# A change to a kernel

A Trainium2 kernel in raw Bass. Each change is traced through the code before it is run; then its result is given, and at the end why.

## The inputs

From the reference program:

~~~python
D_MODEL = 1024
BATCH = 1
SEQ = 512
DEPTH = 1
HEAD_DIM = 64
N_ATTN_HEADS = 8
ATTN_WIDTH = N_ATTN_HEADS * HEAD_DIM
N_SGU_GROUPS = 8
SGU_GROUP_DIM = 64
SGU_WIDTH = N_SGU_GROUPS * SGU_GROUP_DIM
MIX_WIDTH = ATTN_WIDTH + SGU_WIDTH
IN_WIDTH = 3 * ATTN_WIDTH + 2 * SGU_WIDTH
DILATION_PATTERNS = ((128, 1), (512, 4), (2048, 16))
SGU_CHUNK = 128
ROPE_THETA = 500000.0
ROT_DIM = HEAD_DIM // 4
N_GROUPS = 4
EXPERTS_PER_GROUP = 8
TOP_K = 2
EXPERT_FF = 256
LN_EPS = 1e-5
NEG_INF = -1e30
DEEPNORM_ALPHA = (2 * DEPTH) ** 0.25
DEEPNORM_BETA = (8 * DEPTH) ** -0.25
DEPTH_2 = 2
GRID_W = 64
CTX_LEN = 256
N_EVEN = (DEPTH_2 + 1) // 2
N_ODD = DEPTH_2 // 2
EPS = 1e-6
ROPE_BASE = 10000.0
CHUNK = 128
Q_BLOCK = 128
RET_HEADS = 8
RET_DK = 64
RET_DV = 64
RET_WIDTH = RET_HEADS * RET_DV
SSD_HEADS = 8
SSD_HEADDIM = 64
SSD_INNER = SSD_HEADS * SSD_HEADDIM
SSD_GROUPS = 2
SSD_STATE = 128
SSD_CONV = 5
CONV_CH = SSD_INNER + 2 * SSD_GROUPS * SSD_STATE
MLA_HEADS = 16
def setup_inputs(seed=0):
    out = dict(first_inputs(seed))
    for name, value in second_inputs(seed + 1).items():
        if name != "x":
            out[name + "_2"] = value
    return out
def setup_inputs(seed=0):
    import zlib
    import numpy as np
    out = dict(_drawn_inputs(seed))
    spreads = {}
    factors = {'sgu_ln_b': 7.937,
     'b_group': 8.0,
     'b_expert': 8.0,
     'ssd_conv_b_2': 6.224,
     'ssd_d_2': 8.0,
     'ssd_norm_w_2': 8.0,
     'ret_gn_w_2': 8.0,
     'mla_q_norm_w_2': 8.0,
     'mla_kv_norm_w_2': 8.0,
     'final_norm_w_2': 2.79}
    for name, (base, spread) in spreads.items():
        noise = np.random.default_rng([zlib.crc32(name.encode()), seed]).standard_normal(out[name].shape)
        drawn = base * np.exp(spread * noise) if base else spread * noise
        out[name] = jnp.asarray(drawn.astype(out[name].dtype))
    for name, factor in factors.items():
        out[name] = (out[name] * factor).astype(out[name].dtype)
    return out
~~~

## The kernel

This version passes the check below. Parts that the changes do not touch are left out, as marked.

~~~python
from contextlib import ExitStack
import numpy as np
import concourse.bass as bass
from concourse import mybir
P = 128
F32 = mybir.dt.float32
F32R = mybir.dt.float32r
I32 = mybir.dt.int32
U32 = mybir.dt.uint32
NTILE = 39
ALU = mybir.AluOpType
ACT = mybir.ActivationFunctionType
AX = mybir.AxisListType.X
S, CTX, D = 512, 256, 1024
# ... lines 15 to 18 left out
EPS1, EPS2 = 1e-5, 1e-6
# ... lines 20 to 22 left out
def constants():
# ... lines 24 to 36 left out
    half = i // 64
# ... lines 38 to 50 left out
class Queue:
    def __init__(self, sem):
        self.sem, self.n, self.items = sem, 0, []
    def __call__(self, f, *after):
        self.n += 1
        self.items.append((f, after, self.sem, 1))
        return (self.sem, self.n)
    def group(self, fs, *after):
        for k, f in enumerate(fs):
            last = k == len(fs) - 1
            self.items.append((f, after if k == 0 else (), self.sem if last else None, 1))
        self.n += 1
        return (self.sem, self.n)
    def dma(self, f, sem, *after):
        self.items.append((f, after, sem, 16))
    def now(self):
        return (self.sem, self.n)
# ... lines 68 to 80 left out
        for f, after, sem, by in self.items:
# ... lines 82 to 97 left out
class Line:
# ... lines 99 to 108 left out
    def flush(self):
        for _ in self.stages:
            self.push(None)
class Counter:
    def __init__(self, sem):
        self.sem, self.n = sem, 0
    def next(self):
        self.n += 16
        return (self.sem, self.n)
def program(nc, A, out, upto=99):
    ctx = ExitStack()
    with ctx:
        def sb(name, cols, dt=F32):
            return ctx.enter_context(nc.sbuf_tensor(name, [P, cols], dt))
# ... lines 123 to 128 stand in the diff
        cT = sb("cT", 16)
        gate = sb("gate", 2 * D)
        sm = sb("sm", 292)
        with ExitStack() as same:
            ring = [same.enter_context(nc.sbuf_tensor(f"ring{i}", [P, 4096], F32)) for i in range(RING)]
        ring_r = [sb(f"rest{i}", 4096, F32R) for i in range(RING)]
        PS = ctx.enter_context(nc.psum_tensor("PS", [P, 4096], F32))
        era = ExitStack()
        ctx.callback(era.close)
        def new_era():
            era.close()
            def tensor(name, cols, dt=F32):
                return era.enter_context(nc.sbuf_tensor(name, [P, cols], dt))
# ... lines 142 to 154 left out
        era0 = mixer_tensors("0")
        AT, MIX, R, X = (era0[n] for n in ("AT", "MIX", "R", "X"))
# ... lines 157 to 160 left out
        ident, ones, iot = C["ident"], C["ones"], C["iot"]
        pe, act, dve, sp, pool = (Queue(sem(n)) for n in ("s_pe", "s_act", "s_dve", "s_sp", "s_pool"))
        ring_sem = [Counter(sem(f"s_w{i}")) for i in range(RING)]
        half_sem = [Counter(sem(f"s_wh{i}")) for i in range(2 * RING)]
        load_sem = Counter(sem("s_ld"))
        out_sem = Counter(sem("s_out"))
        bank_free = [[] for _ in range(8)]
        released = [0] * 8
        state = {"released": 0, "w": 0}
        def bank(n=1):
            i = min((max(released[k:k + n]), k) for k in range(9 - n)
                    if all(bank_free[q] is not None for q in range(k, k + n)))[1]
            after = [bank_free[i + k] for k in range(n)]
            for k in range(n):
                bank_free[i + k] = None
            return i, after
        def release(i, tok, n=1):
            for k in range(n):
                bank_free[i + k] = [tok]
                state["released"] += 1
                released[i + k] = state["released"]
        def bk(i, n=512, at=0):
            return PS[:, 512 * i + at:512 * i + at + n]
        w_free = [[] for _ in range(RING)]
        def weights(parts):
            i = state["w"] % RING
            state["w"] += 1
            at, views = 0, []
            after, w_free[i] = w_free[i], None
            assert after is not None, "weights still in use"
            for src in parts:
                k, n = src.shape[0] // P, src.shape[1]
                dst = ring[i][:, at:at + k * n].rearrange("p (k n) -> p k n", k=k)
                tok = ring_sem[i].next()
                sp.dma(lambda e, d=dst, s=src: e.dma_start(d, s.rearrange("(k p) n -> p k n", p=P)),
                       ring_sem[i].sem, after)
                views.append(dst)
                at += k * n
            return i, views, tok
        def spent(i, tok):
# ... lines 201 to 207 stand in the diff
            cut = lambda a: a.rearrange("p (k n) -> p k n", k=8)
            def fetch(u):
                j = u % 4
                at = slice(2048 * (j % 2), 2048 * (j % 2) + 2048)
                slot = (first + j // 2) % RING
                tok = half_sem[j].next()
                sp.dma(lambda e: e.dma_start(cut(ring[slot][:, at]), srcs[u].rearrange("(k p) n -> p k n", p=P)),
                       half_sem[j].sem, half_free[j])
                loaded.append((ring[slot][:, at], ring_r[slot][:, at], tok))
            def split(u):
                raw, rest, tok = loaded[u]
                hi = era0["HI"][:, 2048 * (u % 2):2048 * (u % 2) + 2048]
                t1 = copy_a(hi, raw, tok, hi_free[u % 2])
                t2 = low_part(rest, raw, hi, t1)
                parts.append((cut(hi), cut(rest), [t1, t2]))
            def done(u):
                def release_(tok):
                    half_free[u % 4] = [tok]
                    hi_free[u % 2] = [tok]
                return release_
            for u in range(min(3, len(srcs))):
                fetch(u)
            split(0)
            for u in range(len(srcs)):
                if u + 1 < len(srcs):
                    split(u + 1)
                yield (*parts[u], done(u))
                if u + 3 < len(srcs):
                    fetch(u + 3)
            for i in range(RING):
                w_free[(first + i) % RING] = [half_free[2 * i], half_free[2 * i + 1]]
            state["w"] = first + (len(srcs) - 1) % 4 // 2 + 1
        def three(ws, xs):
            terms = []
            for (wh, wl), (xh, xl) in zip(ws, xs):
                terms += [(wh, xh), (wh, xl), (wl, xh)]
            return terms
        def load(dst, src, *after, slow=False):
            tok = load_sem.next()
            sp.dma(lambda e: e.dma_start(dst, src, allow_slow_non_contiguous=slow), load_sem.sem, *after)
# ... lines 248 to 250 left out
        def all_done():
            return [pe.now(), act.now(), dve.now()]
        later = Later()
        def copy_a(dst, src, *after, scale=None):
            if scale is None:
                return act(lambda e: e.copy(dst, src), *after)
            return act(lambda e: e.mul(dst, src, scale), *after)
        def func(dst, src, f, *after, **kw):
            return act(lambda e: e.activation(dst, src, f, **kw), *after)
# ... lines 260 to 263 left out
        def tt(dst, a, b, op, *after):
            return dve(lambda e: e.tensor_tensor(dst, a, b, op), *after)
        def ts(dst, a, s1, s2, op0, op1, *after):
            if op1 is None:
                return dve(lambda e: e.tensor_scalar(dst, a, s1, None, op0), *after)
            return dve(lambda e: e.tensor_scalar(dst, a, s1, s2, op0, op1), *after)
        def stt(dst, a, s, b, op0, op1, *after):
            return dve(lambda e: e.scalar_tensor_tensor(dst, a, s, b, op0, op1), *after)
        def red(dst, a, op, *after, neg=False):
            return dve(lambda e: e.tensor_reduce(dst, a, AX, op, negate=neg), *after)
        def recip(dst, a, *after):
            return dve(lambda e: e.reciprocal(dst, a), *after)
        def mms(terms, *after):
            return pe.group([lambda e, t=t: e.matmul(t[0], t[1], t[2], start=t[3], stop=t[4]) for t in terms],
                            *after)
        def acc(o_, pairs):
            n = len(pairs)
            return [(o_, l, r, k == 0, k == n - 1) for k, (l, r) in enumerate(pairs)]
# ... lines 282 to 284 left out
        def bc(ap, n):
            return ap.unsqueeze(2).to_broadcast([P, ap.shape[1], n])
# ... lines 287 to 299 left out
        hl = H[:, 0:4 * D].rearrange("p (t d) -> p t d", t=4)
        t_in = load(hl, A["x"][0].rearrange("(t p) d -> p t d", p=P))
        sem2 = Counter(sem("s_ld2"))
        sp.counters = [load_sem, sem2, out_sem]
        def load2(dst, src, *after, slow=False):
            tok = sem2.next()
            sp.dma(lambda e: e.dma_start(dst, src, allow_slow_non_contiguous=slow), sem2.sem, *after)
            return tok
        sem3 = Counter(sem("s_ld3"))
        sp.counters.append(sem3)
        def load_p(dst, src, *after):
            tok = sem3.next()
            pool.dma(lambda e: e.dma_start(dst, src), sem3.sem, *after)
            return tok
        adav = [ada[:, 96 * l:96 * l + 96].rearrange("p (c s) -> p c s", s=2) for l in range(2)]
        t_c = func(cond, cond, ACT.Silu, t_in)
        i, fr = bank()
# ... lines 317 to 355 left out
        xH, xL = (era0[n][:, a:a + 4096].rearrange("p (k t) -> p k t", k=8) for n, a in (("ATr", 0), ("MIXr", 2048)))
# ... lines 357 to 360 left out
        def to_T(dst, src_tiles, nk, *after):
            last = []
            for k in range(nk):
                for t0 in range(0, len(src_tiles), 4):
                    tl = src_tiles[t0:t0 + 4]
# ... lines 366 to 368 left out
                    t = evac(dst[:, k, 128 * t0:128 * (t0 + len(tl))], bk(i, 128 * len(tl)), t)
# ... lines 370 to 372 left out
        tx = []
        for k in range(8):
            i, fr = bank()
            t = turns([(bk(i, 128, 128 * j), hl[:, j, 128 * k:128 * k + 128]) for j in range(4)], fr, t_in)
            t1 = copy_a(xH[:, k, :], bk(i), t)
# ... lines 378 to 384 stand in the diff
        t_pos = load2(posi, A["positions"][0].rearrange("(t p) -> p t", p=P), d0, slow=True)
        lnc = X[:, 4096:6144].rearrange("p (t s) -> p t s", t=4)
        t_lnc = load2(X[:, 4096:6144], A["lnc"], d0)
# ... lines 388 to 412 left out
        t_s = func(sin1, rr, ACT.Sin, t)
# ... lines 414 to 426 left out
        def proj(w, tw, aT, nk, n, tiles, *after, col=0, n0=0):
            for t in tiles:
                i, fr = bank()
                tok = mms(acc(bk(i, n), [(aT[:, k, 128 * t:128 * t + 128], w[:, k, n0:n0 + n]) for k in range(nk)]),
                          tw, fr, *after)
                yield t, i, tok
# ... lines 433 to 439 left out
        def rope(x, heads, width, r0, half, cs, sn, u, v, *after):
            xv = x.rearrange("p (h d) -> p h d", d=width)[:, :, r0:r0 + 2 * half]
            xr = xv.rearrange("p h (a f) -> p h a f", a=2)
            uu = u[:, 0:heads * 2 * half].rearrange("p (h a f) -> p h a f", a=2, f=half)
            vv = v[:, 0:heads * 2 * half].rearrange("p (h a f) -> p h a f", a=2, f=half)
            shape = [P, heads, 2, half]
            t1 = tt(uu, xr, cs.unsqueeze(1).unsqueeze(1).to_broadcast(shape), ALU.mult, *after)
            t2 = tt(vv, xr, sn.unsqueeze(1).unsqueeze(1).to_broadcast(shape), ALU.mult, *after)
            tt(xr[:, :, 0, :], uu[:, :, 0, :], vv[:, :, 1, :], ALU.subtract, t1, t2)
            return tt(xr[:, :, 1, :], uu[:, :, 1, :], vv[:, :, 0, :], ALU.add, t1, t2)
        ra, rb = X[:, 192:320], X[:, 320:448]
        def turn_head(x, tr, dst, half, t):
            i, fr = bank()
            tp = turns([(bk(i, 128, 128 * b), x[:, 128 * b:128 * b + 128]) for b in range(2)], tr, fr)
# ... lines 454 to 480 stand in the diff
                tr = rope(x, 4, 64, 0, 8, cos1[:, 8 * t:8 * t + 8], sin1[:, 8 * t:8 * t + 8], ra, rb,
                          tok2, t_rope1, dve.now())
                later.push(turn_head, x, tr, dst, half, t)
            unit_ = next(w_units)
# ... lines 485 to 488 left out
        def layer_norm(x, n, g, b, eps, *after):
# ... lines 490 to 495 left out
            t = func(rstd, rstd, ACT.Sqrt, t)
            t = recip(rstd, rstd, t)
            t = ts(x, x, mean_var[:, 0:1], rstd, ALU.subtract, ALU.mult, t)
# ... lines 499 to 501 left out
        def sgu(t, t_vn):
            i, fr = bank()
            tz = mms([(bk(i, 64, 64 * g), wspT[:, g, :], vst[:, t, 64 * g:64 * g + 64], True, True)
                      for g in range(8)], t_vn, t_wspT, fr)
            z = tmp[2 + t % 2]
            tz = tt(z.rearrange("p (g d) -> p g d", g=8), bk(i).rearrange("p (g d) -> p g d", g=8), bc(bsp, 64),
# ... lines 508 to 514 stand in the diff
        for g0 in (0, 4):
            i, fr = bank()
            t = turns([(bk(i, 128, 128 * j), wsp[:, g0 + j, :]) for j in range(4)], t_m, fr)
            t_wsp = evac(wspT[:, g0:g0 + 4, :], bk(i).rearrange("p (g t) -> p g t", g=4), t)
            release(i, t_wsp)
            t_wspT = [t_wsp] if g0 == 0 else t_wspT + [t_wsp]
        bsp = X[:, 640:648]
        i, fr = bank()
# ... lines 523 to 529 stand in the diff
            later.push(sgu, t, t_vn)
        later.flush()
        for _ in w_units:
            pass
        d1 = all_done()
        units = [(h, t) for h in range(8) for t in range(4)]
# ... lines 536 to 538 left out
        for n in range(len(units) + 3):
            if n < len(units):
                h, t = units[n]
# ... lines 542 to 590 left out
        def add1(t, c, i, tok):
            hv = hl[:, t, 512 * c:512 * c + 512]
# ... lines 593 to 597 left out
        h1_sem = Counter(sem("s_h1"))
        sp.counters.append(h1_sem)
# ... lines 600 to 616 left out
        def add_norm1(t, c, i, tok):
            tok = add1(t, c, i, tok)
            if c == 1:
                later.flush()
                t_h1 = layer_norm(hl[:, t, :], 1024, lnr[:, 0:1024], lnr[:, 1024:2048], EPS1, tok, t_ln)
                h1_at = h1_sem.next()
                pool.dma(lambda e: e.dma_start(h1d[128 * t:128 * t + 128, :], hl[:, t, :]), h1_sem.sem, t_h1)
# ... lines 624 to 641 left out
        wd_sem = [Counter(sem(f"s_wd{j}")) for j in range(3)]
        hg_sem = [Counter(sem(f"s_hg{j}")) for j in range(3)]
        yo_sem = [Counter(sem(f"s_yo{j}")) for j in range(2)]
# ... lines 645 to 650 left out
        third_sem, third_free = Counter(sem("s_w3")), [[]]
        def fetch_up(j, *after):
# ... lines 653 to 657 left out
            if j % 3 == 0:
                halves_ = [h.rearrange("p (k n) -> p k n", k=4) for h in third]
                third_sem.next()
                tok = third_sem.next()
                sp.dma(lambda e: first_part(e, halves_[0], 0), third_sem.sem, third_free[0], t_ej, d4, *after)
# ... lines 663 to 665 left out
            else:
                i = j % 3 - 1
                dst = ring[i][:, :].rearrange("p (k n) -> p k n", k=8)
                tok = ring_sem[i].next()
                sp.dma(lambda e: first_part(e, dst, 0), ring_sem[i].sem, w_free[i], t_ej, *after)
                W[j] = (w_free, i, [dst[:, k, :] for k in range(8)], tok)
            up_at[j] = v
        def fetch_down(j):
            b = j % 3
            WD[j] = wd_sem[b].next()
            sp.dma(lambda e: e.dma_start(wdb[b], wd_all[bass.ds(up_at[j]["e"], 1)].rearrange("o p k n -> (o p) k n")),
                   wd_sem[b].sem, wd_free[b])
        def fetch_rows(j):
            b = j % 3
            HG[j] = hg_sem[b].next()
# ... lines 681 to 730 left out
        i, fr = bank()
# ... lines 732 to 735 left out
        tok = mms(terms, t, fr)
# ... lines 737 to 747 left out
        src, dst = pa, pb_
# ... lines 749 to 786 left out
        i, fr = bank()
        tok = mms(acc(bk(i, NTILE), terms), t, fr)
        for f in fill:
            f()
        while ada_at[0] < 25:
            t_ada = adaln_step()
# ... lines 793 to 823 left out
        def down(j):
            b, tw_, x = j % 3, WD[j], j % 2
            te = []
# ... lines 827 to 835 left out
            ty = yo_sem[x].next()
            act.dma(lambda e: e.dma_start(yd[128 * j:128 * j + 128, :], yo[x]), yo_sem[x].sem, te)
            yo_free[x] = [ty]
        aT = AT[:, :].rearrange("p (k t) -> p k t", k=8)
        ss = sm[:, 280:292]
        ht = H[:, :].rearrange("p (t d) -> p t d", t=6)
# ... lines 842 to 865 left out
        gv = gate[:, :].rearrange("p (s d) -> p s d", s=2)
        def gates(l, m, both, *after):
            last = []
            for q in range(2 if both else 1):
                for k0 in (0, 4):
                    i, fr = bank()
                    for k in range(k0, k0 + 4):
                        dg = cols(128)
                        t_ = ts(dg, ident, adav[l][:, 8 * m + k, q:q + 1], None, ALU.mult, None,
                                t_ada, pe.now(), *after)
                        t_ = mms([(bk(i, 128, 128 * (k - k0)), ones, dg, True, True)], t_, fr)
                    t_ = copy_v(gv[:, q, 128 * k0:128 * k0 + 512], bk(i), t_)
                    release(i, t_)
            return t_
        def add2(t, c, i, tok):
            x = X[:, 5120 + 512 * (add_n[0] % 2):5632 + 512 * (add_n[0] % 2)]
# ... lines 882 to 888 stand in the diff
        t_ctx = load_p(ht[:, 4:6, :], A["ctx_2"][0].rearrange("(t p) d -> p t d", p=P), d4)
        hnb = [MIX[:, 2688:3712], R[:, 11264:12288]]
        hnb_free, ta = [[d4], [d4]], {}
        t_scaled = [act(lambda e, t=t: e.mul(hl[:, t, :], hl[:, t, :], ALPHA), t_h1d, d4) for t in range(4)]
        def ctx_tail(t, tn):
            ta[t], tp = norm_tail(t, hnb[t % 2], aT[:, :, 128 * t:128 * t + 128], 0, 0, 1, tn)
# ... lines 895 to 922 left out
        W0 = A["ret_ssd_w_in_2"][0]
# ... lines 924 to 932 left out
        qtmp = [X[:, 0:512], X[:, 512:1024]]
# ... lines 934 to 952 left out
        cmb_sem = [Counter(sem(f"s_cmb{t}")) for t in range(4)]
# ... lines 954 to 957 left out
        for h, r_ in zip(third, (0, 512)):
            t_wv = third_sem.next()
            h = h.rearrange("p (k n) -> p k n", k=4)
            sp.dma(lambda e, h=h, r_=r_: e.dma_start(h, W0[r_:r_ + 512, 1024:1536].rearrange("(k p) n -> p k n", p=P)),
                   third_sem.sem, third_free[0])
            w_v += [h[:, k, :] for k in range(4)]
        def values(t, *after):
            i, fr = bank()
            tok = mms(acc(bk(i), [(aT[:, k, 128 * t:128 * t + 128], w_v[k]) for k in range(8)]), t_wv, ta[t], fr)
            release(i, copy_a(rv[:, t, :], bk(i), tok, *after))
            return tok
        cmb_free = [d4, d4]
        def first_norm(t, tn):
            last, tp = norm_tail(t, hnb[t % 2], aT[:, :, 128 * t:128 * t + 128], 0, 0, 1, tn)
# ... lines 972 to 977 stand in the diff
                t_cmb = cmb_sem[t].next()
                pool.dma(lambda e, n=t + 4 * s_, dst=dst: e.indirect_dma_start(
                    dst, None, yd, bass.IndirectOffsetOnAxis(sidx[:, n:n + 1], 0)),
                    cmb_sem[t].sem, cmb_free[t % 2], [yo_free[0][0], yo_free[1][0]], t_sidx)
            t1 = stt(hl[:, t, :], ca, w1c[:, t:t + 1], hl[:, t, :], ALU.mult, ALU.add, t_scaled[t], t_cmb)
# ... lines 983 to 988 stand in the diff
            if t % 2 == 0:
                values(4 + t // 2, d4)
        normed.flush()
        if upto < 3:
            return finish(ctx, nc, pe, act, dve, sp, pool)
        d5 = all_done()
        pr = X[:, 4096:4096 + 64]
        dl, dtb, alog, dsk = pr[:, 0:16], pr[:, 16:32], pr[:, 32:48], pr[:, 48:56]
        load_p(dl, row(A["ret_decay_logit_2"][0].rearrange("a h -> (a h)"), 16), d5)
        load_p(dtb, row(A["ssd_dt_bias_2"][0].rearrange("a h -> (a h)"), 16), d5)
        load_p(alog, row(A["ssd_a_log_2"][0].rearrange("a h -> (a h)"), 16), d5)
        load_p(dsk, row(A["ssd_d_2"][0], 8), d5)
        cw = MIX[0:6, 0:1024]
        load_p(cw[0:5, :], A["ssd_conv_w_2"][0], d5)
        load_p(cw[5:6, :], A["ssd_conv_b_2"][0].rearrange("(a n) -> a n", a=1), d5)
        gnw, snw = X[:, 3072:3584], X[:, 3584:4096]
        load_p(gnw, row(A["ret_gn_w_2"][0], 512), d5)
        t_pr = load_p(snw, row(A["ssd_norm_w_2"][0], 512), d5)
# ... lines 1007 to 1011 left out
        def softplus(x, n, u, v, *after):
            t = ts(u, x, -1.0, None, ALU.mult, None, *after)
            t = tt(u, x, u, ALU.min, t)
            t = func(u, u, ACT.Exp, t)
            t = ts(v, u, 1.0, None, ALU.add, None, t)
            w_ = cols(n)
            t1 = func(w_, v, ACT.Ln, t)
            t = ts(v, v, 1.0, None, ALU.subtract, None, t, t1)
            z = cols(n)
            t = ts(z, v, 0.0, None, ALU.is_equal, None, t)
            t = tt(v, v, z, ALU.add, t)
            t = tt(w_, w_, z, ALU.add, t)
            t = recip(v, v, t)
            t = tt(w_, w_, u, ALU.mult, t)
            t = tt(w_, w_, v, ALU.mult, t)
            t = ts(x, x, 0.0, None, ALU.max, None, t)
            return tt(x, x, w_, ALU.add, t)
# ... lines 1029 to 1033 left out
        CU, WW, ET = X[:, 4208:4224], X[:, 4224:4240], X[:, 4240:4256]
        t = ts(CU[:, 0:8], la[:, 0:8], C["jp1"], None, ALU.mult, None, t)
        t = ts(CU[:, 8:16], la[:, 8:16], C["rj"], None, ALU.mult, None, t)
        t = ts(ET, la, 128.0, None, ALU.mult, None, t)
        t = tt(WW, ET, CU, ALU.subtract, t)
        t = func(WW, WW, ACT.Exp, t)
        t = func(ET, ET, ACT.Exp, t)
        t = func(CU, CU, ACT.Exp, t)
        nlb = sA
        t_nl = ts(nlb, la, -1.0, None, ALU.mult, None, t)
        Dr = X[:, 1024:2048].rearrange("p (h i) -> p h i", h=8)
        td = X[:, 2048:2176]
        for h in range(8):
# ... lines 1047 to 1055 stand in the diff
        t_cw = copy_v(X[:, 4256:4304], bk(i, 48), t)
        release(i, t_cw)
        mx = MIX[:, :].rearrange("p (t d) -> p t d", t=6)
        vh = lambda a: a.rearrange("p (h d) -> p h d", h=8)
# ... lines 1060 to 1066 stand in the diff
            vw_free, S_free, S_tok, y_tok = [[d], [d]], [[d], [d]], None, {}
            w_used[0], w_used[1], begun[:] = [d], [d], d
            yv = lambda t: mx[:, t, y0:y0 + 512]
            k_ = 0
            tp_ = None
            for dr, order in ((1, (5, 4, 3, 2, 1, 0)), (0, (4, 5, 0, 1, 2, 3))):
                c8 = slice(8 * dr, 8 * dr + 8)
                def weighted(t):
                    nonlocal k_
                    k_ += 1
                    return k_ % 2, tt(vh(vws[k_ % 2]), vh(val(t)), bc(wts(t)[:, c8], 64), ALU.mult, d, vw_free[k_ % 2])
                nxt_v = weighted(order[0])
                if dr:
# ... lines 1080 to 1085 stand in the diff
                        kb, tv_ = nxt_v
                        vw = vws[kb]
                        i, fr = bank()
                        t_kv = mms([(bk(i, w_, a_), l_, vw[:, a_:a_ + w_], True, True) for a_, w_, l_ in kv(t)],
# ... lines 1090 to 1092 left out
                    if n_:
                        S = Ss[n_ % 2]
                        i, fr = bank()
                        t_in_ = mms([(bk(i, w_, a_), l_, S[:, a_:a_ + w_], True, True) for a_, w_, l_ in inter(t)],
# ... lines 1097 to 1139 left out
        def ret_prep(t, b):
# ... lines 1141 to 1143 left out
            for j in range(2):
                i, fr = bank()
                rows_ = slice(64 * j, 64 * j + 64)
                raw_.append((i, mms([(bk(i, 128, 128 * g), rkT[rows_, g, 128 * t:128 * t + 128],
                                      rqT[rows_, g, 128 * t:128 * t + 128], True, True) for g in range(4)],
                                     fr, list(begun))))
            def rest():
                last = []
                for j, (i, tok) in enumerate(raw_):
                    last.append(tt(pair(wv, j), bk(i).rearrange("p (h i) -> p h i", h=4), pair(Dr, j), ALU.mult,
                                   tok, t_D, w_used[b]))
# ... lines 1155 to 1187 stand in the diff
        bt = R[:, 6144:7680].rearrange("p (t d) -> p t d", t=6)
        raw = [R[:, 7680 + 776 * j:8456 + 776 * j] for j in range(2)]
        cv = [R[:, 9232 + 768 * j:10000 + 768 * j] for j in range(2)]
        sx = [R[:, 10768 + 0:11536], X[:, 0:768]]
        d6 = all_done()
# ... lines 1193 to 1214 stand in the diff
            for t0, nt in ((0, 4), (4, 2)):
                i, fr = bank()
                tp = turns([(bk(i, 128, 128 * q), src[:, 128 * (t0 + q):128 * (t0 + q) + 128]) for q in range(nt)],
                           t1, fr)
                to = (xt[:, t0:t0 + nt, 128 * blk:128 * blk + 128] if blk < 4
                      else bt[:, t0:t0 + nt, 128 * (blk - 4):128 * (blk - 4) + 128])
                release(i, evac(to, bk(i, 128 * nt).rearrange("p (t d) -> p t d", t=nt), tp))
                sx_free[j] = [tp]
        def decays():
            i, fr = bank()
            tok = mms([(bk(i, 96), C["U"], fl(lad), True, True), (bk(i, 96, 96), C["L"], fl(lad), True, True),
                       (bk(i, 96, 192), ones, fl(lad), True, True)], t_lad, fr)
# ... lines 1227 to 1229 left out
            t1 = copy_v(to_, pv(192), tok)
            release(i, t1)
            t1 = tt(fl(ws), fl(to_), fl(cu), ALU.subtract, t1)
            t1 = func(fl(ws), fl(ws), ACT.Exp, t1)
            t1 = tt(fl(ws), fl(ws), fl(dt), ALU.mult, t1)
# ... lines 1235 to 1244 stand in the diff
                n += 1
# ... lines 1246 to 1253 stand in the diff
                if pend:
                    turn_x(*pend.pop())
                for t0, ln, at in SEG:
                    dst = cv[j][:, t0:t0 + ln]
                    t1 = ts(dst, raw[j][:, at - 2:at - 2 + ln], cwc[:, blk, 0:1], None, ALU.mult, None,
                            tcp, cv_free[j], t_cw)
                    for tap in range(1, 5):
                        t1 = stt(dst, raw[j][:, at - 2 + tap:at - 2 + tap + ln], cwc[:, blk, tap:tap + 1], dst,
# ... lines 1262 to 1272 stand in the diff
        T1 = R[:, 9856:10880].rearrange("p (h i) -> p h i", h=8)
        t_ncu = ts(fl(ncu), fl(cu), -1.0, None, ALU.mult, None, t_ec, all_done())
        used = {"E": [], "G1": [], "T1": []}
        def ssd_prep(t, b):
            wide = lambda a: a.unsqueeze(1).to_broadcast([P, 8, P])
            pool(lambda e: e.tensor_tensor(G1, wide(C["SL"]), bc(dt[:, t, 8:16], P), ALU.mult), t_ncu, pool.now())
            tg = pool(lambda e: e.tensor_tensor(G2, wide(C["U"]), bc(dt[:, t, 0:8], P), ALU.mult), used["E"])
            t_g2 = pool(lambda e: e.tensor_tensor(G2, G2, G1, ALU.add), tg)
            i0, fr0 = bank()
            tsc = mms([(bk(i0, 128, 128 * g), bmT[:, g, 128 * t:128 * t + 128], cmT[:, g, 128 * t:128 * t + 128],
                        True, True) for g in range(2)], fr0, list(begun))
            t1_used = used["T1"]
            for h in range(0, 8, 2):
# ... lines 1286 to 1288 left out
                for j in range(2):
                    t1 = func(T1[:, h + j, :], bk(i, 128, 256 * j), ACT.Identity, tok, t1_used,
                              bias=ncu[:, t, h + j:h + j + 1])
                for j in range(2):
                    t2 = stt(Eb[:, h + j, :], bk(i, 128, 256 * j + 128), cu[:, t, 8 + h + j:9 + h + j],
                             T1[:, h + j, :], ALU.subtract, ALU.min, t1, used["E"])
                release(i, t2)
            used["T1"] = [t2]
            te = func(X[:, 1024:2048], X[:, 1024:2048], ACT.Exp, t2)
            wv = Wb2[b].rearrange("p (h i) -> p h i", h=8)
            def rest():
                t3 = tt(wv, Eb, G2, ALU.mult, te, t_g2, w_used[b])
                used["E"] = [t3]
                for g in range(2):
                    t4 = tt(wv[:, 4 * g:4 * g + 4, :], wv[:, 4 * g:4 * g + 4, :],
                            bk(i0, 128, 128 * g).unsqueeze(1).to_broadcast([P, 4, 128]), ALU.mult, t3, tsc)
# ... lines 1305 to 1332 stand in the diff
        tm = to_T(aT, [mx[:, t, :] for t in range(6)], 8, d7)
        def ffn(l, ntile, w_out, oT_, n_tok, ready_, finished):
            nonlocal t_g
            d = all_done()
            first = state["w"] % RING
# ... lines 1338 to 1365 left out
            def unit(src):
# ... lines 1367 to 1373 left out
                tok = half_sem[j].next()
# ... lines 1375 to 1385 left out
            aH, aL = v8k(atH), v8k(atL)
# ... lines 1387 to 1486 left out
            for m_, (what, g, srcs) in enumerate(steps):
                cur = nxt
                if m_ == 2:
                    t_g = gates(l, 5, ntile > 4, d)
# ... lines 1491 to 1519 left out
        hn1, aT1, cq, hn1_free, w_1 = None, None, None, [[], [], []], []
# ... lines 1521 to 1527 left out
        AT, MIX, R, X = (era1[n] for n in ("AT", "MIX", "R", "X"))
        aT = aT1
# ... lines 1530 to 1547 left out
        def latent_tail(done, dst, x, nk, w0_, t, tn):
            for k0 in range(0, nk, 4):
                m_ = min(4, nk - k0)
# ... lines 1551 to 1557 left out
        i, fr = bank()
# ... lines 1559 to 1562 left out
        s, (w, w2), tw = w_1[1]
        for t, i, tok in proj(w, tw, aT, 8, 256, range(4)):
# ... lines 1565 to 1575 left out
        s, (w,), tw = weights([W1[:, 1024:1056]])
        for t, i, tok in proj(w, tw, aT, 8, 32, range(6)):
# ... lines 1578 to 1583 left out
        t_g = gates(1, 2, False, all_done())
# ... lines 1585 to 1603 left out
        for hf in range(2):
# ... lines 1605 to 1638 left out
            units = [(h, t) for h in range(8) for t in range(4)]
# ... lines 1640 to 1688 left out
        def scale_and_store(t, tok):
            tok = norm_rstd(t, tok)
            tk = stt(ht[:, t, :], ht[:, t, :], ss[:, 6 + t:7 + t], fw, ALU.mult, ALU.mult, tok, t_fw)
            out_sem.next()
            sp.dma(lambda e: e.dma_start(out[0, 128 * t:128 * t + 128, :], ht[:, t, :]), out_sem.sem, tk)
# ... lines 1694 to 1698 left out
def finish(ctx, nc, pe, act, dve, sp, pool):
    block = ctx.enter_context(nc.Block())
    @block.tensor
    def _(e):
        pe.emit(e)
    @block.scalar
    def _(e):
        act.emit(e)
    @block.vector
    def _(e):
        dve.emit(e)
    @block.gpsimd
    def _(e):
        pool.emit(e)
    @block.sync
    def _(e):
# ... lines 1715 to 1737 left out
~~~

## The check

Each version is built for the chip and then run in the instruction-level simulator with its race detector on. The run must end, and the outputs must be finite and agree with the reference within bounds. A version can fail by a data race, a semaphore race, a deadlock, NaN or inf, wrong values, a read of memory that it has not written, or a refusal by the build. The simulator fills memory that was never written with NaN and refuses most reads of bytes that still belong to an earlier tile.

## Change 1, to the kernel above

~~~diff
--- before.py
+++ after.py
@@ -123,6 +123,8 @@
         def sem(name):
             return ctx.enter_context(nc.semaphore(name))
         RING = 2
+        with ExitStack() as same:
+            H_r = same.enter_context(nc.sbuf_tensor("Hr", [P, 6 * D], F32R))
         H = sb("H", 6 * D)
         con = sb("con", sum(w for _, w in CONST))
         ada = sb("ada", 2 * 96)
@@ -201,7 +203,7 @@
             w_free[i] = [tok]
         def low_part(dst, x, hi, *after):
             return dve(lambda e: e.tensor_tensor(dst, x, hi.bitcast(F32), ALU.subtract), *after)
-        def units(srcs, hi_free):
+        def weight_parts(srcs, hi_free):
             first, loaded, parts = state["w"] % RING, [], []
             half_free = [w_free[(first + j // 2) % RING] for j in range(4)]
             assert all(f is not None for f in half_free), "weights still in use"
@@ -378,7 +380,7 @@
             tx = [t1, low_part(xL[:, k, :], bk(i), xH[:, k, :], t1)]
             release(i, tx)
         w_in = A["w_in"][0]
-        w_units = units([w_in[:, 256 * u:256 * u + 256] for u in (4, 5, 6, 7, 0, 1, 2, 3, 8, 9)], [[], []])
+        w_units = weight_parts([w_in[:, 256 * u:256 * u + 256] for u in (4, 5, 6, 7, 0, 1, 2, 3, 8, 9)], [[], []])
         unit_ = next(w_units)
         d0 = all_done()
         posi = X[:, 0:4].bitcast(I32)
@@ -454,27 +456,27 @@
             tmp_free[t % 2] = [tp]
             release(i, evac(dst[:, 2 * half:2 * half + 2, 128 * t:128 * t + 128],
                             bk(i, 256).rearrange("p (k t) -> p k t", k=2), tp))
-        def proj3(unit_, tiles=range(4)):
+        def proj3(unit_, xH, xL, tiles, *after):
             wh, wl, tw, done = unit_
             for t in tiles:
                 i, fr = bank()
                 ts_ = slice(128 * t, 128 * t + 128)
                 tok = mms(acc(bk(i, 256), three([(xH[:, k, ts_], xL[:, k, ts_]) for k in range(8)],
-                                                [(wh[:, k, :], wl[:, k, :]) for k in range(8)])), tw, tx, fr)
+                                                [(wh[:, k, :], wl[:, k, :]) for k in range(8)])), tw, fr, *after)
                 done(tok)
                 yield t, i, tok
         for half in range(2):
-            for t, i, tok in proj3(unit_):
+            for t, i, tok in proj3(unit_, xH, xL, range(4), tx):
                 release(i, evac(vt[:, t, 256 * half:256 * half + 256], bk(i, 256), tok))
             unit_ = next(w_units)
         for half in range(2):
-            for t, i, tok in proj3(unit_):
+            for t, i, tok in proj3(unit_, xH, xL, range(4), tx):
                 t_u = func(ut[:, t, 256 * half:256 * half + 256], bk(i, 256), ACT.Gelu, tok)
                 release(i, t_u)
             unit_ = next(w_units)
         for u in range(4):
             dst, half = (qT, kT)[u // 2], u % 2
-            for t, i, tok in proj3(unit_):
+            for t, i, tok in proj3(unit_, xH, xL, range(4), tx):
                 x = tmp[t % 2][:, 0:256]
                 tok2 = copy_a(x, bk(i, 256), tok, tmp_free[t % 2])
                 release(i, tok2)
@@ -508,7 +510,7 @@
                     ALU.add, tz, t_bsp)
             release(i, tz)
             tt(mix1[:, t, :], z, ut[:, t, :], ALU.mult, tz, t_u)
-        for t, i, tok in proj3(unit_):
+        for t, i, tok in proj3(unit_, xH, xL, range(4), tx):
             release(i, func(vst[:, t, 0:256], bk(i, 256), ACT.Gelu, tok))
         t_m = tt(wsp, wsp, C["L"].unsqueeze(1).to_broadcast([P, 8, 128]), ALU.mult, t_ld2)
         wspT = X[:, 2048:3072].rearrange("p (g t) -> p g t", g=8)
@@ -523,7 +525,7 @@
         t = turns([(bk(i, 8), X[0:8, 512:640])], t_ld2, fr)
         t_bsp = copy_v(bsp, bk(i, 8), t)
         release(i, t_bsp)
-        for t, i, tok in proj3(next(w_units)):
+        for t, i, tok in proj3(next(w_units), xH, xL, range(4), tx):
             t_v = func(vst[:, t, 256:512], bk(i, 256), ACT.Gelu, tok)
             release(i, t_v)
             t_vn = layer_norm(vst[:, t, :], 512, rows[:, 0:512], rows[:, 512:1024], EPS1, t_v, t_ld2)
@@ -882,7 +884,7 @@
             add_n[0] += 1
             t1 = tt(x, bk(i), gv[:, t // 4, 512 * c:512 * c + 512], ALU.mult, tok, t_g)
             hv = ht[:, t, 512 * c:512 * c + 512]
-            tt(hv, hv, x, ALU.add, t1)
+            tt(hv, hv, x, ALU.add, t1, t_back[t])
             return t1
         add_n = [0]
         d4 = all_done()
@@ -972,6 +974,9 @@
             hnb_free[t % 2] = [tp]
             ta[t] = last
         normed = Later()
+        hd = nc.dram_tensor("hd", (S, D), F32).ap()
+        hd_sem = Counter(sem("s_hd"))
+        sp.counters.append(hd_sem)
         for t in range(4):
             ca, cb = cmb[2 * (t % 2):2 * (t % 2) + 2]
             for s_, dst in enumerate((ca, cb)):
@@ -983,6 +988,8 @@
             t1 = stt(hl[:, t, :], cb, w2c[:, t:t + 1], hl[:, t, :], ALU.mult, ALU.add, t1)
             cmb_free[t % 2] = t1
             t_h = layer_norm(hl[:, t, :], 1024, lnr[:, 2048:3072], lnr[:, 3072:4096], EPS1, t1)
+            h_kept = hd_sem.next()
+            act.dma(lambda e, t=t: e.dma_start(hd[128 * t:128 * t + 128, :], hl[:, t, :]), hd_sem.sem, t_h)
             tn = norm_head(t, hnb[t % 2], t_h, hnb_free[t % 2])
             normed.push(first_norm, t, tn)
             q_k(*((0, 4), (0, 5), (1, 4), (1, 5))[t])
@@ -1047,9 +1054,23 @@
             t = ts(td, C["dm"], la[:, h:h + 1], None, ALU.mult, None, t_nl, t_v, dve.now())
             t = stt(Dr[:, h, :], C["dm"], nlb[:, 8 + h:9 + h], td, ALU.mult, ALU.min, t)
         t_D = func(X[:, 1024:2048], X[:, 1024:2048], ACT.Exp, t)
+        dt = X[:, 4344:4440].rearrange("p (t n) -> p t n", t=6)
+        s, (w,), tw = weights([W0[:, 3584:3600]])
+        for t, i, tok in proj(w, tw, aT, 8, 16, range(6)):
+            t_dt = tt(dt[:, t, :], bk(i, 16), dtb, ALU.add, tok, t_pr)
+            release(i, t_dt)
+        spent(s, tok)
+        fl = lambda a: a.rearrange("p t n -> p (t n)")
+        t_sp = softplus(fl(dt), 96, X[:, 5632:5728], X[:, 5728:5824], t_dt)
         for t in range(4):
             q_k(1, t)
         later.flush()
+        raw_used = [pe.now()]
+        aH, aL = (a.rearrange("p (k t) -> p k t", k=8) for a in (H_r[:, :], era0["ATr"][:, :]))
+        parts_done = []
+        def part(k):
+            t1 = copy_a(aH[:, k, :], aT[:, k, :], d5, (hd_sem.sem, hd_sem.n), raw_used)
+            parts_done.append(low_part(aL[:, k, :], aT[:, k, :], aH[:, k, :], t1))
         cwc = X[:, 4256:4304].rearrange("p (b j) -> p b j", b=8)
         i, fr = bank()
         t = turns([(bk(i, 6, 6 * b), cw[:, 128 * b:128 * b + 128]) for b in range(8)], t_pr, fr)
@@ -1060,7 +1081,7 @@
         Wb2 = [X[:, 2048:3072], X[:, 0:1024]]
         w_used, begun = [[], []], []
         Eb = X[:, 1024:2048].rearrange("p (h i) -> p h i", h=8)
-        def scan(y0, val, inter, kv, prep, mask, cum, wts, tot, *after):
+        def scan(y0, val, inter, kv, prep, mask, cum, wts, tot, *after, side=()):
             d = [all_done(), *after]
             vws, t1s = [X[:, 4608:5120], gate[:, 0:512]], [X[:, 5120:5632], gate[:, 512:1024]]
             Ss, msk = [X[:, 5632:6144], gate[:, 1024:1536]], gate[:, 1536:2048]
@@ -1080,6 +1101,8 @@
                     tp_ = prep(order[0], 0)()
                 for n_, t in enumerate(order):
                     t_w = tp_
+                    if side:
+                        side.pop(0)()
                     if dr and n_ < 5:
                         rest = prep(order[n_ + 1], (n_ + 1) % 2)
                     if n_ < 5:
@@ -1155,33 +1178,44 @@
                     release(i, last[-1])
                 return last
             return rest
+        w_first = state["w"] % RING
+        w_units = weight_parts([W0[:, a:a + 256] for a in (1536, 1792, *range(2560, 3584, 256), 2048, 2304)], [[d5], [d5]])
+        w_0 = []
         scan(0, lambda t: rv[:, t, :],
              lambda t: [(128 * p, 128, rqT[:, p, 128 * t:128 * t + 128]) for p in range(4)],
              lambda t: [(128 * p, 128, rk[:, t, 128 * p:128 * p + 128]) for p in range(4)],
-             ret_prep, True, lambda t: CU, lambda t: WW, lambda t: ET)
+             ret_prep, True, lambda t: CU, lambda t: WW, lambda t: ET,
+             side=[lambda: w_0.append(next(w_units))] + [lambda k=k: part(k) for k in range(8)])
         if upto < 4:
             return finish(ctx, nc, pe, act, dve, sp, pool)
-        s, (w,), tw = weights([W0[:, 1536:2048]])
         xs_, sq = X[:, 4608:5120], X[:, 5120:5632]
         g8 = X[:, 4304:4328]
+        g8c = X[:, 5632:5728]
         ts0 = all_done()
-        for t, i, tok in proj(w, tw, aT, 8, 512, range(6)):
-            sg = qtmp[t % 2]
-            tg = func(sg, bk(i), ACT.Silu, tok, ts0, dve.now())
+        sg = R[:, 4608:7680].rearrange("p (t d) -> p t d", t=6)
+        v48 = g8c[:, 48:96]
+        for t in range(6):
+            y, m_ = mx[:, t, 0:512], g8c[:, 8 * t:8 * t + 8]
+            t1 = red(m_, vh(y), ALU.add, ts0)
+            t1 = ts(m_, m_, 1.0 / 64, None, ALU.mult, None, t1)
+            t1 = tt(vh(y), vh(y), bc(m_, 64), ALU.subtract, t1)
+            t1 = tt(sq, y, y, ALU.mult, t1, dve.now())
+            t1 = red(v48[:, 8 * t:8 * t + 8], vh(sq), ALU.add, t1)
+        t1 = ts(v48, v48, 1.0 / 64, EPS2, ALU.mult, ALU.add, t1)
+        t1 = func(v48, v48, ACT.Sqrt, t1)
+        t_sd = recip(v48, v48, t1)
+        for t, i, tok in proj3(w_0[0], aH, aL, range(6), parts_done):
+            release(i, func(sg[:, t, 0:256], bk(i, 256), ACT.Silu, tok, ts0))
+        for t in range(6):
+            y = mx[:, t, 0:512]
+            t1 = tt(vh(y), vh(y), bc(v48[:, 8 * t:8 * t + 8], 64), ALU.mult, t_sd)
+            t1 = tt(y, y, gnw, ALU.mult, t1)
+        w_1 = next(w_units)
+        for t, i, tok in proj3(w_1, aH, aL, range(6), parts_done):
+            tg = func(sg[:, t, 256:512], bk(i, 256), ACT.Silu, tok)
             release(i, tg)
             y = mx[:, t, 0:512]
-            t1 = red(g8[:, 0:8], vh(y), ALU.add, ts0, dve.now())
-            t1 = ts(g8[:, 0:8], g8[:, 0:8], 1.0 / 64, None, ALU.mult, None, t1)
-            t1 = tt(vh(xs_), vh(y), bc(g8[:, 0:8], 64), ALU.subtract, t1)
-            t1 = tt(sq, xs_, xs_, ALU.mult, t1)
-            t1 = red(g8[:, 8:16], vh(sq), ALU.add, t1)
-            t1 = ts(g8[:, 8:16], g8[:, 8:16], 1.0 / 64, EPS2, ALU.mult, ALU.add, t1)
-            t1 = func(g8[:, 8:16], g8[:, 8:16], ACT.Sqrt, t1)
-            t1 = recip(g8[:, 8:16], g8[:, 8:16], t1)
-            t1 = tt(vh(xs_), vh(xs_), bc(g8[:, 8:16], 64), ALU.mult, t1)
-            t1 = tt(xs_, xs_, gnw, ALU.mult, t1)
-            tt(y, xs_, sg, ALU.mult, t1, tg)
-        spent(s, tok)
+            t_y = tt(y, y, sg[:, t, :], ALU.mult, tg, t1)
         bmT = R[:, 3072:4608].rearrange("p (g t) -> p g t", g=2)
         cmT = R[:, 4608:6144].rearrange("p (g t) -> p g t", g=2)
         xt = R[:, 0:3072].rearrange("p (t d) -> p t d", t=6)
@@ -1193,22 +1227,14 @@
         tz = [dve(lambda e, j=j: e.memset(raw[j], 0.0), d6) for j in range(2)]
         cv_free, raw_free, sx_free = [[], []], [[tz[0]], [tz[1]]], [[], []]
         SEG = ((0, 512, 2), (512, 256, 518))
-        dt = R[:, 11536:11632].rearrange("p (t n) -> p t n", t=6)
         lad = R[:, 11632:11728].rearrange("p (t n) -> p t n", t=6)
         cu = R[:, 11728:11824].rearrange("p (t n) -> p t n", t=6)
         to_ = R[:, 11824:11920].rearrange("p (t n) -> p t n", t=6)
         ws = R[:, 11920:12016].rearrange("p (t n) -> p t n", t=6)
         ec = R[:, 12016:12112].rearrange("p (t n) -> p t n", t=6)
-        fl = lambda a: a.rearrange("p t n -> p (t n)")
-        s, (w,), tw = weights([W0[:, 3584:3600]])
-        for t, i, tok in proj(w, tw, aT, 8, 16, range(6)):
-            t_dt = tt(dt[:, t, :], bk(i, 16), dtb, ALU.add, tok, d6)
-            release(i, t_dt)
-        spent(s, tok)
-        t = softplus(fl(dt), 96, R[:, 12112:12208], X[:, 5712:5808], t_dt)
         ea = X[:, 4328:4344]
         te = func(ea, alog, ACT.Exp, t_pr)
-        t = tt(lad, dt, ea.unsqueeze(1).to_broadcast([P, 6, 16]), ALU.mult, t, te)
+        t = tt(lad, dt, ea.unsqueeze(1).to_broadcast([P, 6, 16]), ALU.mult, t_sp, te)
         t_lad = ts(fl(lad), fl(lad), -1.0, None, ALU.mult, None, t)
         n, pend = 0, []
         def turn_x(blk, src, j, t1):
@@ -1235,10 +1261,11 @@
             t2 = func(fl(to_), fl(to_), ACT.Exp, t1)
             t_ec = func(fl(ec), fl(cu), ACT.Exp, t2)
             return t_ec
-        for c in range(2):
-            s, (w,), tw = weights([W0[:, 2560 + 512 * c:3072 + 512 * c]])
-            for b in range(4):
-                blk = 4 * c + b
+        for c in range(4):
+            for b in range(2):
+                if b == 0:
+                    wh, wl, tw, used_ = next(w_units)
+                blk = 2 * c + b
                 if blk == 2:
                     t_ec = decays()
                 j = n % 2
@@ -1246,8 +1273,11 @@
                 tcp = []
                 for t0, ln, at in SEG:
                     i, fr = bank()
-                    tok = mms(acc(bk(i, ln), [(w[:, k, 128 * b:128 * b + 128], aT[:, k, t0:t0 + ln])
-                                              for k in range(8)]), tw, fr)
+                    bs = slice(128 * b, 128 * b + 128)
+                    tok = mms(acc(bk(i, ln), three([(wh[:, k, bs], wl[:, k, bs]) for k in range(8)],
+                                                   [(aH[:, k, t0:t0 + ln], aL[:, k, t0:t0 + ln]) for k in range(8)])),
+                              tw, fr)
+                    used_(tok)
                     tq = copy_a(raw[j][:, at:at + ln], bk(i, ln), tok, raw_free[j], d6)
                     release(i, tq)
                     tcp.append(tq)
@@ -1262,11 +1292,10 @@
                                  ALU.mult, ALU.add, t1)
                 raw_free[j] = [t1]
                 dst = sx[j] if blk < 4 else (bmT if blk < 6 else cmT)[:, blk % 2, :]
-                t1 = func(dst, cv[j], ACT.Silu, t1, sx_free[j] if blk < 4 else None, bias=cwc[:, blk, 5:6])
+                t1 = func(dst, cv[j], ACT.Silu, t1, sx_free[j] if blk < 4 else t_y, bias=cwc[:, blk, 5:6])
                 cv_free[j] = [t1]
                 if blk < 6:
                     pend.append((blk, dst, j, t1))
-            spent(s, tok)
         ncu = R[:, 7680:7776].rearrange("p (t n) -> p t n", t=6)
         G1 = R[:, 7808:8832].rearrange("p (h i) -> p h i", h=8)
         G2 = R[:, 8832:9856].rearrange("p (h i) -> p h i", h=8)
@@ -1305,28 +1334,62 @@
                 release(i0, t4)
                 return t4
             return rest
+        sz = ring[w_first][:, 0:3072].rearrange("p (t d) -> p t d", t=6)
+        sz_free, sz_done, z_used = all_done(), [[], []], []
+        def z_projection():
+            for half in range(2):
+                for t, i, tok in proj3(next(w_units), aH, aL, range(6)):
+                    yield
+                    sz_done[half] = copy_a(sz[:, t, 256 * half:256 * half + 256], bk(i, 256), tok, sz_free)
+                    release(i, sz_done[half])
+                    z_used[:] = [tok]
+            yield
+        z_steps = z_projection()
+        for _ in range(3):
+            next(z_steps)
         scan(512, lambda t: xt[:, t, :],
              lambda t: [(256 * g, 256, cmT[:, g, 128 * t:128 * t + 128]) for g in range(2)],
              lambda t: [(256 * g, 256, bt[:, t, 128 * g:128 * g + 128]) for g in range(2)],
-             ssd_prep, False, lambda t: ec[:, t, :], lambda t: ws[:, t, :], lambda t: to_[:, t, :], t_ec)
-        t_g = gates(0, 2, True, all_done())
-        s, (w,), tw = weights([W0[:, 2048:2560]])
+             ssd_prep, False, lambda t: ec[:, t, :], lambda t: ws[:, t, :], lambda t: to_[:, t, :], t_ec,
+             side=[lambda: next(z_steps)] * 9)
+        next(z_steps)
         ts0 = all_done()
-        for t, i, tok in proj(w, tw, aT, 8, 512, range(6)):
-            sg = qtmp[t % 2]
-            tg = func(sg, bk(i), ACT.Silu, tok, ts0, dve.now())
-            release(i, tg)
+        t_xd = [pool(lambda e, t=t: e.tensor_tensor(vh(xt[:, t, :]), vh(xt[:, t, :]), bc(dsk, 64), ALU.mult), ts0)
+                for t in range(6)]
+        dgs = [a.rearrange("p (k i) -> p k i", k=8) for a in (R[:, 7808:8832], R[:, 8832:9856])]
+        t_dg = [pool(lambda e, q=q: e.tensor_tensor(dgs[q], ident.unsqueeze(1).to_broadcast([P, 8, P]),
+                                                    bc(adav[0][:, 16:24, q], P), ALU.mult), t_ada, ts0)
+                for q in range(2)]
+        for t in range(6):
             y = mx[:, t, 512:1024]
-            t1 = tt(vh(xs_), vh(xt[:, t, :]), bc(dsk, 64), ALU.mult, ts0, dve.now())
-            t1 = tt(xs_, xs_, y, ALU.add, t1)
-            t1 = tt(xs_, xs_, sg, ALU.mult, t1, tg)
-            t1 = func(sq, xs_, ACT.Square, t1, accum_out=g8[:, 16:17])
-            t1 = ts(g8[:, 16:17], g8[:, 16:17], 1.0 / 512, EPS2, ALU.mult, ALU.add, t1)
-            t1 = func(g8[:, 16:17], g8[:, 16:17], ACT.Sqrt, t1)
-            t1 = recip(g8[:, 16:17], g8[:, 16:17], t1)
-            t1 = ts(xs_, xs_, g8[:, 16:17], None, ALU.mult, None, t1)
-            t_mx = tt(y, xs_, snw, ALU.mult, t1)
-        spent(s, tok)
+            t_s = func(sz[:, t, :], sz[:, t, :], ACT.Silu, sz_done)
+            t1 = tt(y, y, xt[:, t, :], ALU.add, t_xd[t], ts0)
+            t1 = tt(y, y, sz[:, t, :], ALU.mult, t1, t_s)
+            t_q = func(sq, y, ACT.Square, t1, act.now(), accum_out=g8[:, t:t + 1])
+        t_z = t1
+        t1 = ts(g8[:, 0:6], g8[:, 0:6], 1.0 / 512, EPS2, ALU.mult, ALU.add, t_q)
+        t1 = func(g8[:, 0:6], g8[:, 0:6], ACT.Sqrt, t1)
+        t_rs = recip(g8[:, 0:6], g8[:, 0:6], t1)
+        for t in range(6):
+            y = mx[:, t, 512:1024]
+            t_mx = stt(y, y, g8[:, t:t + 1], snw, ALU.mult, ALU.mult, t_rs)
+        t_g = []
+        for q in range(2):
+            for c in range(2):
+                i, fr = bank()
+                t1 = mms([(bk(i), ones, dgs[q][:, 4 * c:4 * c + 4, :], True, True)], fr, t_dg[q])
+                t_g.append(copy_a(gv[:, q, 512 * c:512 * c + 512], bk(i), t1, ts0))
+                release(i, t_g[-1])
+        for _ in w_units:
+            pass
+        w_free[w_first] = [t_z]
+        state["w"] += 1
+        t_back = []
+        for t in range(4):
+            t_back.append(cmb_sem[t].next())
+            pool.dma(lambda e, t=t: e.dma_start(hl[:, t, :], hd[128 * t:128 * t + 128, :]), cmb_sem[t].sem,
+                     (hd_sem.sem, hd_sem.n), z_used)
+        t_back += [load_p(ht[:, 4:6, :], A["ctx_2"][0].rearrange("(t p) d -> p t d", p=P), z_used)] * 2
         if upto < 5:
             return finish(ctx, nc, pe, act, dve, sp, pool)
         d7 = all_done()
~~~

### Trace

1. The hunks in order.
   - (a) `H_r` [P, 6144] F32R is allocated in a closed stack just before `H`.
   - (b) `units` becomes `weight_parts`.
   - (c) `proj3` takes `xH, xL, tiles, *after`, with six call sites.
   - (d) `add2` waits `t_back[t]`.
   - (e) DRAM `hd`, semaphore `s_hd`, and four ACT stores of `hl`.
   - (f) `dt` moves to X[4344:4440], with its projection and softplus earlier. `part(k)` fills `aH` (H) and `aL` (ATr).
   - (g) `scan` gets `side`, and eight split weight units are set up.
   - (h) The retention gate is rewritten with `sg` in R[4608:7680] and `g8c` in X[5632:5728].
   - (i) The conv uses four units of 256 columns.
   - (j) `sz` goes in `ring[w_first]`, a z generator is added, Pool builds `dgs` and `xt*dsk`, the gate rows come from matmuls, and H is reloaded.

2. Space and alias. `H_r` is freed before `H = sb("H", 6 * D)`, which has the same size, so H takes its address. The same construction puts `ring_r` over `ring`. Net growth is zero. `aH` is 8 x 768 = 6144 columns, exactly H.

3. Call sites. The old body waited `tx` itself. All first-layer calls now pass `tx` through `*after` into `mms(..., tw, fr, *after)`. The later `units = [(h, t) ...]` no longer matters to `weight_parts`, which is a separate name.

4. Is H saved before it is overwritten? `act.dma(... hd[...], hl[:, t, :])` waits `t_h`, the end of the layer norm. There are four increments of 16, and the only value waited for is `hd_sem.n` = 64, which is full completion of all four; partial counts cannot meet it. The Trainium skill (DMA page) says only the full count means that all data landed. `part` waits that value, d5 and `raw_used`. The norm reads of `ht` precede d5. Rows 4:6 are not saved but are reloaded from `A["ctx_2"]`, as `t_ctx` did.

5. `part(k)` may write ATr over the bytes of `aT`. Who still reads raw `aT`? The dt projection, `q_k` and `values` are queued before `raw_used = [pe.now()]`. The ACT copy waits that token, and the DVE subtraction waits the copy. The subtraction then reads and writes element by element at one address, like `low_part(rest, raw, ...)`. `scan` itself reads rqT, rkT, rk and rv. This closes.

6. The dt projection moved earlier. `weights([W0[:, 3584:3600]])` needs slot `state["w"] % 2` free while `q_k(1, t)` still has its weights. The old next call used the same slot after `q_k(1, t)`. Where `q_k` spends its slots is left out. With no `spent` near the flush, release must sit in `q_k` or the omitted lines, and the q weights are plausibly finished after their own tiles. `proj` carries no wait on `ta`, so it leans on PE having already waited through `values` and the first `q_k` tiles, partly omitted. `dtb` is covered by `t_pr`, the last value of `s_ld3`. Scratch X[5632:5824] is written after `t_dt`, which waited `t_pr`, itself after d5. X[4344:4440] begins where `ea` ends (4344) and ends before `vws` at 4608.

7. Side steps. The retention scan has 2 x 6 = 12 trips and the list has 1 + 8 = 9 entries, so all are popped and `parts_done` has 8 tokens before `proj3(w_0[0], ...)`. The generator body runs at its first `next`, and `state["w"]` is not altered between, so `w_first` equals `first`.

8. Units by hand. Columns 1536 and 1792 are u0 and u1; 2560 to 3328 are u2 to u5; 2048 and 2304 are u6 and u7.
   - Consumption is `w_0`, `w_1`, four in the conv and two in z, which is 8.
   - u0 fetches 0, 1, 2 and splits 0 and 1. On resume fetch(3) goes to half 3. A middle fetch, u6, takes half 2 and waits u2's PE token. The last is fetch(7), on resuming after u4.
   - HI alternates by u % 2, and split(2) waits u0's token.
   - The first HI writes wait d5. They are on ACT, after ACT's evacuation of any `values` matmul.
   - Conv blk = 2c + b runs 0 to 7, matching 128-column pieces of 2560 to 3584.
   - Conv matmuls omit `parts_done`, but PE waited it in `proj3` and its matmuls run in program order.

9. Retention gate. Six `red` results go to X[5632:5680] and variances to X[5680:5728]. The later `ts` waits the last `red` on DVE, a strict FIFO engine, and its semaphore count includes the earlier ones. y is centred in place, scaled, multiplied by `gnw`, then by `sg`. Half 0 of `sg` is covered by the later ACT token `tg`. The formula equals the old one.

10. Is `sg` overwritten too soon? cmT (4608:6144) waits `t_y`. bt (6144:7680) is filled by turns of blocks 4 and 5, whose Silu also waited `t_y`. `lad` at R[11632:] lost its d6 wait, but the DVE memsets of `raw` waited d6 earlier in the same queue.

11. z generator. It has 12 inner yields plus a final one, 13. The calls are 3 + 9 + 1 = 13. One bank stays held between steps; its release is always queued at the next step, so no wait points at a later instruction. Scan holds `i0` plus kv, state and output banks, and eight banks leave room as far as the printed lines show.

12. `sz` occupies columns 0:3072 of slot `first`, the halves of u4 and u5. `sz_free = all_done()` follows the conv matmuls on them, and u6 and u7 are in the other slot. No fetch enters slot `first` later. `w_free[w_first] = [t_z]` follows the last `sz` read. `state["w"]` becomes first + 2, then + 1, so the other slot goes first, with its `half_free` tokens.

13. Pool work. `xt*dsk` waits ts0. `dgs` overlay G1 and G2, whose last DVE reader `t3` waited `t_g2`, and ts0 includes `t3`. All operands are SBUF, so the GpSimd rule on PSUM is kept. The elementwise work stays on each core's own partitions.

14. Gate rows. `ones` times diag(ada columns 16:24) gives the broadcast of m = 2, as `gates(0, 2, True)` did. The moving operand is [P, 4, 128] against an output of [P, 512]: 512 fp32 fill one bank, with equal element counts. The builder's view of differing ranks is not shown. `t_g` lists all four copies.

15. Norm. Squares sum to g8[:, t], X[4304:4310]. `ts` waits the last `t_q`, and y is rewritten only after `t_rs`. `dt` in X is untouched by this.

16. Reload. Pool DMAs wait hd = 64 and `z_used`, the token of half 1, tile 5, hence every PE read of `aH`. `cmb_sem[t]` moves on one step for each, alone in flight. `add2` indexes 0 to 5 in a list of 6. The ctx reload is on shared `s_ld3`; the earlier `t_pr` waits are met before z. A further `load_p` before `add2` would matter, but those lines are left out.

17. Weighing. The riskiest new access is the reuse of H: overwritten in `part` and restored before `add2`. It is closed by `(hd_sem.sem, hd_sem.n)`, by `z_used` and by `t_back[t]`. Remaining doubt lies in the slot released by `q_k`, the matmul operand rank and the omitted X layout. No printed line yields a fault, so the forecast is a pass.

Verdict before the run: it passes the check (chance of passing: 73 in 100).

### Result

The version passed the check.

## Why change 1 passed

A near version failed with a semaphore race:

~~~text
SemaphoreRace: DVE (I-15970) waits for semaphore $114 s_ld3 >= 160, which can be met by Pool (I-18210) (incremented it to 160) and also by Pool (I-18215) (incremented it to 240): on hardware the wait may pass after either.
~~~

From that version to this one:

~~~diff
--- before.py
+++ after.py
@@ -1181,10 +1181,10 @@
         w_first = state["w"] % RING
         w_units = weight_parts([W0[:, a:a + 256] for a in (1536, 1792, *range(2560, 3584, 256), 2048, 2304)], [[d5], [d5]])
-        w_0 = next(w_units)
+        w_0 = []
         scan(0, lambda t: rv[:, t, :],
              lambda t: [(128 * p, 128, rqT[:, p, 128 * t:128 * t + 128]) for p in range(4)],
              lambda t: [(128 * p, 128, rk[:, t, 128 * p:128 * p + 128]) for p in range(4)],
              ret_prep, True, lambda t: CU, lambda t: WW, lambda t: ET,
-             side=[lambda k=k: part(k) for k in range(8)])
+             side=[lambda: w_0.append(next(w_units))] + [lambda k=k: part(k) for k in range(8)])
         if upto < 4:
             return finish(ctx, nc, pe, act, dve, sp, pool)
@@ -1205,5 +1205,5 @@
         t1 = func(v48, v48, ACT.Sqrt, t1)
         t_sd = recip(v48, v48, t1)
-        for t, i, tok in proj3(w_0, aH, aL, range(6), parts_done):
+        for t, i, tok in proj3(w_0[0], aH, aL, range(6), parts_done):
             release(i, func(sg[:, t, 0:256], bk(i, 256), ACT.Silu, tok, ts0))
         for t in range(6):
@@ -1336,5 +1336,5 @@
             return rest
         sz = ring[w_first][:, 0:3072].rearrange("p (t d) -> p t d", t=6)
-        sz_free, sz_done = all_done(), [[], []]
+        sz_free, sz_done, z_used = all_done(), [[], []], []
         def z_projection():
             for half in range(2):
@@ -1343,11 +1343,14 @@
                     sz_done[half] = copy_a(sz[:, t, 256 * half:256 * half + 256], bk(i, 256), tok, sz_free)
                     release(i, sz_done[half])
+                    z_used[:] = [tok]
             yield
         z_steps = z_projection()
+        for _ in range(3):
+            next(z_steps)
         scan(512, lambda t: xt[:, t, :],
              lambda t: [(256 * g, 256, cmT[:, g, 128 * t:128 * t + 128]) for g in range(2)],
              lambda t: [(256 * g, 256, bt[:, t, 128 * g:128 * g + 128]) for g in range(2)],
              ssd_prep, False, lambda t: ec[:, t, :], lambda t: ws[:, t, :], lambda t: to_[:, t, :], t_ec,
-             side=[lambda: next(z_steps)] * 12)
+             side=[lambda: next(z_steps)] * 9)
         next(z_steps)
         ts0 = all_done()
@@ -1382,6 +1385,10 @@
         w_free[w_first] = [t_z]
         state["w"] += 1
-        t_back = [load_p(hl[:, t, :], hd[128 * t:128 * t + 128, :], (hd_sem.sem, hd_sem.n), ts0) for t in range(4)]
-        t_back += [load_p(ht[:, 4 + t, :], A["ctx_2"][0][128 * t:128 * t + 128, :], ts0) for t in range(2)]
+        t_back = []
+        for t in range(4):
+            t_back.append(cmb_sem[t].next())
+            pool.dma(lambda e, t=t: e.dma_start(hl[:, t, :], hd[128 * t:128 * t + 128, :]), cmb_sem[t].sem,
+                     (hd_sem.sem, hd_sem.n), z_used)
+        t_back += [load_p(ht[:, 4:6, :], A["ctx_2"][0].rearrange("(t p) d -> p t d", p=P), z_used)] * 2
         if upto < 5:
             return finish(ctx, nc, pe, act, dve, sp, pool)
~~~

It holds because each reload into H has a completion wait that only its own DMA can satisfy. H is overwritten by `part(k)` and must be back before `add2` executes `tt(hv, hv, x, ALU.add, t1, t_back[t])`.

The near version sent six reloads through `load_p`, hence through one semaphore. Six steps of 16 that begin at 160 end at 240, the message's two values. The printed `load_p` calls before them on this semaphore number nine, which gives 144. The DVE wait for 160 is thus likely the first row tile's wait in `add2`. Nothing holds the sixth DMA back until that wait passes, or until the increments that it counts have been made.

The rule comes from the message, and the Trainium skill's DMA page agrees: DMAs in flight on one semaphore can fill each other's count, so each in-flight slot that is waited for on its own needs its own.

Here the four `hl` tiles use `t_back.append(cmb_sem[t].next())`, one semaphore each. Those semaphores' gathers were consumed long before. The context rows became one `load_p` of `ht[:, 4:6, :]`, shared by `* 2`, so `s_ld3` has a single DMA in flight from this group.

The data side is closed by `(hd_sem.sem, hd_sem.n)`, where 64 means that all four saves landed, and by `z_used`, the last PE read of `aH`. The chip was not run.

The trace in hindsight. The forecast was right. Step 16 decided it: it put each tile's reload on `cmb_sem[t]`, "alone in flight", and saw the context reload on the shared `s_ld3`. It did not spell out that several loads in flight on `s_ld3`, waited for one by one, would race.

Step 1(c) is false: "six call sites". The diff alters five existing `proj3` calls: `vt`, `ut`, the `qT`/`kT` loop, and the two for `vst`. Three new ones bring the total to eight.

Step 6 rested on left-out lines and a guess about where `q_k` spends its slots. Step 11's bank room and step 16's remark on a further `load_p` also depended on unseen lines. The pass settles for the checker the slot release, the bank supply and the [P, 4, 128] moving operand of step 14.

To carry over. When a change reloads several tiles by DMA and consumers wait for them one by one, check that no two of those DMAs are in flight on one semaphore with a wait for an intermediate value. Check too that the save's full count and the last reader of the borrowed buffer gate the reload.
